# A change to a kernel

A Trainium2 kernel in raw Bass. Each change is traced through the code before it is run; then its result is given, and at the end why.

## The inputs

From the reference program:

~~~python
D_MODEL = 1024
BATCH = 1
SEQ = 512
DEPTH = 1
CHUNK = 64
EPS = 1e-6
A_HEADS = 8
A_HEAD_DIM = 64
A_WIDTH = A_HEADS * A_HEAD_DIM
A_LEFT_CHUNKS = 8
A_MAX_REL = 128
B_HEADS = 8
B_KEY_DIM = 64
B_VAL_DIM = 64
B_KWIDTH = B_HEADS * B_KEY_DIM
B_VWIDTH = B_HEADS * B_VAL_DIM
C_HEADS = 8
C_Q_RANK = 256
C_KV_RANK = 128
C_NOPE = 64
C_ROPE = 32
C_V = 64
C_WIDTH = C_HEADS * C_V
C_QBLOCK = 128
ROPE_BASE = 10000.0
N_BRANCH = 3
BRANCH_WIDTH = 512
D_FF = 4 * D_MODEL
IN_SPLIT_SIZES = (A_WIDTH, A_WIDTH, A_WIDTH,
                  B_KWIDTH, B_KWIDTH, B_VWIDTH, B_VWIDTH,
                  C_Q_RANK, C_KV_RANK, C_ROPE,
                  N_BRANCH * D_MODEL)
IN_COLS = sum(IN_SPLIT_SIZES)
DEPTH_2 = 2
HEAD_DIM = 64
N_FOX_HEADS = D_MODEL // (2 * HEAD_DIM)
N_RET_HEADS = D_MODEL // (2 * HEAD_DIM)
FOX_WIDTH = N_FOX_HEADS * HEAD_DIM
RET_WIDTH = N_RET_HEADS * HEAD_DIM
MIX_WIDTH = FOX_WIDTH + RET_WIDTH
D_FF_2 = -(-8 * D_MODEL // (3 * 128)) * 128
CONV_WIDTH = 3
def setup_inputs(seed=0):
    out = dict(first_inputs(seed))
    for name, value in second_inputs(seed + 1).items():
        if name != "x":
            out[name + "_2"] = value
    return out
def setup_inputs(seed=0):
    import zlib
    import numpy as np
    out = dict(_drawn_inputs(seed))
    spreads = {}
    factors = {'rel_bias': 8.766,
     'mla_q_norm_g': 7.885,
     'mla_kv_norm_g': 6.112,
     'forget_bias_2': 25.696,
     'conv_b_2': 8.0,
     'ple_norm_w_2': 5.489,
     'hgrn_norm_g': 6.527}
    for name, (base, spread) in spreads.items():
        noise = np.random.default_rng([zlib.crc32(name.encode()), seed]).standard_normal(out[name].shape)
        drawn = base * np.exp(spread * noise) if base else spread * noise
        out[name] = __import__('jax').numpy.asarray(drawn.astype(out[name].dtype))
    for name, factor in factors.items():
        out[name] = (out[name] * factor).astype(out[name].dtype)
    return out
~~~

## The kernel

This version passes the check below. Parts that the changes do not touch are left out, as marked.

~~~python
import numpy as np
import concourse.bass as bass
from concourse import mybir
F32 = mybir.dt.float32
F32R = mybir.dt.float32r
U32 = mybir.dt.uint32
I32 = mybir.dt.int32
ALU = mybir.AluOpType
ACT = mybir.ActivationFunctionType
AX = mybir.AxisListType
P = 128
T = 512
# ... lines 13 to 15 left out
HEADS = 8
PAIRS = HEADS // 2
HD = 64
# ... lines 19 to 27 left out
QR, KVR, NOPE, ROPE = 256, 128, 64, 32
QH = NOPE + ROPE
MASKED = -1.0e30
LEVELS = (0, 256, 128, 64, 32, 16, 8, 4, 2, 1)
LOOK = 2
N_A, N_B, N_MA, N_C, N_UP, N_MB, N_MC, N_O, N_FF = 0, 12, 28, 44, 48, 52, 68, 84, 92
# ... lines 34 to 44 left out
for _name, _n in [("one", 1), ("eps", 1), ("gn_eps", 1), ("inv_freq", 1), ("mix_g", KD), ("ffn_g", KD), ("q_g", 2), ("kv_g", 1),
                  ("hgrn_g", 1), ("lb", PAIRS), ("mid_g", KD), ("final_g", KD), ("mid_attn", KD), ("attn_w", LAYERS * KD), ("ffn_w", LAYERS * KD),
# ... lines 47 to 49 left out
def build(nc, dram, out):
# ... lines 51 to 54 left out
    def alias(name, base, shape, dt=F32, skip=0):
        return nc.alloc_sbuf_tensor_at(name, shape, dt, offset=offset[base] + skip)
# ... lines 57 to 63 left out
    y_lo = sb("y_lo", [P, 12, T], F32R)
    wa = sb("wa", [P, 8, T])
    wb = sb("wb", [P, 8, T])
    wv = sb("wv", [P, TT, T])
    qcur = sb("qcur", [P, 2, T])
    kcur = sb("kcur", [P, 2, T])
    vcur = sb("vcur", [P, TT, P])
    probs = sb("probs", [P, 2, T])
# ... lines 72 to 77 left out
    cols = sb("cols", [P, 20])
    rstd = sb("rstd", [P, T])
    c = {n: consts[:, i, :] for i, n in enumerate(CONSTS)}
    neg_max = [cols[:, 0:1], cols[:, 1:2]]
    prob_sum = [cols[:, 2:3], cols[:, 3:4]]
    inv_sum = [cols[:, 8:9], cols[:, 9:10]]
    lower, rest, ln_rest = cols[:, 4:8], cols[:, 10:14], cols[:, 16:20]
    merged_hi = alias("merged_hi", "wa", [P, KD, T], F32R)
    merged_lo = alias("merged_lo", "wb", [P, KD, T], F32R)
    positions = alias("positions", "vcur", [P, T], I32)
    tail = 8 * T * 4
    decay_tmp = alias("decay_tmp", "y_hi", [P, T], skip=tail)
    s_diag = alias("s_diag", "y_hi", [P, 2, TT, P], skip=tail)
# ... lines 91 to 97 stand in the diff
             [alias("s_ret2", "act_hi", [P, 1280]), alias("s_ret3", "act_hi", [P, 1280], skip=1280 * 4)]]
    decay_tile = [tab] + [alias(f"decay{p}", "act_lo", [P, 2, T], skip=(p - 1) * 2 * T * 4) for p in range(1, PAIRS)]
    v_ret = [vcur[:, :, :], kcur[:, 0, :].rearrange("p (t f) -> p t f", f=P)]
    s_off = (0, 512, 896, 1152)
    aug = slice(HD, HD + 2)
    padded = alias("padded", "tab", [P, T + 2])
    acc = nc.alloc_psum_tensor("acc", [P, 4, T], F32)
    sc = nc.alloc_psum_tensor("sc", [P, 2, T], F32)
    po = nc.alloc_psum_tensor("po", [P, T], F32)
    pt = nc.alloc_psum_tensor("pt", [P, T], F32)
    vstage = qcur[:, 1, :]
    rotated = wb[:, 1, :]
# ... lines 110 to 116 left out
    b_stat = [qcur[:, 0, :], qcur[:, 1, :], kcur[:, 0, :], kcur[:, 1, :]]
    lev_bank = [sc[:, 0, :], sc[:, 1, :], acc[:, 0, :], acc[:, 1, :]]
    cum_dram = nc.dram_tensor("cum_dram", (2, HEADS, T), F32).ap()
    def attn_tiles(l):
        return (y_hi, y_lo, 4) if l else (act_hi, act_lo, 0)
    def par(name, i=0, rows=P):
        first = PARAMS[name][0]
        if isinstance(i, int):
            return params[0:rows, first + i:first + i + 1]
        return params[0:rows, bass.ds(i + first, 1)]
    sems, starts = {}, {}
    def S(name, start=0):
        if name not in sems:
            sems[name] = nc.alloc_semaphore(name)
            if start:
                starts[name] = start
        assert starts.get(name, 0) == start, name
        return sems[name]
# ... lines 135 to 144 left out
    def settle(eng):
        eng.sem_inc(passed, 1)
# ... lines 147 to 149 left out
    n_levels = len(LEVELS)
    def level_bank(n, hh):
        return (po, pt)[hh][:, :] if n % 2 else sc[:, hh, :]
    def exponent_tile(n):
        return kcur[:, 1, :] if n % 2 else qcur[:, 1, :]
    def each_of_four(eng, body):
        with eng.Fori(0, 3) as i:
            body(i, False)
        body(3, True)
# ... lines 159 to 161 left out
    with block as blk:
        @blk.sync
        def _(sp):
            sp.wait_ge(started, 1)
            def load(src, layer, first, count):
# ... lines 167 to 171 left out
                if pairs:
                    with sp.Fori(0, pairs) as i:
# ... lines 174 to 200 left out
            sp.wait_ge(lo_done, N_PANELS + LOOK + 2)
        @blk.tensor
        def _(pe):
# ... lines 204 to 256 left out
            def softmax_pair(pair, scores_of, guest, shares, values=None, src=vstage, rope=None, ready=0):
# ... lines 258 to 281 left out
                at = 0
# ... lines 283 to 329 left out
            def scores_a(p):
                return lambda qt: head_scores(qt, False, True, wa[:, p, :], wa[:, p + 4, :])
            def scores_c(p):
                def scores(qt):
                    kw = (qt + 1) * P
                    cut = slice(qt * P, kw)
                    for hh in range(2):
                        rows = slice(HD * hh, HD * hh + HD)
                        nc.tensor.matmul(sc[:, hh, 0:kw], wa[rows, p, cut], wa[rows, p + 4, 0:kw],
                                         start=True, stop=False)
                    for hh in range(2):
                        at = HD * hh + ROPE * (p % 2)
                        rows = slice(at, at + ROPE)
                        nc.tensor.matmul(sc[:, hh, 0:kw], qcur[rows, p // 2, cut], kcur[rows, 0, 0:kw],
# ... lines 344 to 364 left out
            for p in range(PAIRS):
                pe.wait_ge(acc_free, N_A + 9 + p + 4)
                softmax_pair(p, scores_a(p), guest_panels(p * 4 + N_B, N_B), SHARES8, p, src=wv[:, p, :])
            pe.wait_ge(acc_free, N_MA + 4)
            pe.wait_ge(S("soft_y"), PAIRS)
            pe.wait_ge(S("b_qsilu"), PAIRS)
            def merge_group(first, base):
                def piece(i):
# ... lines 373 to 377 left out
                    if u == 2 and k == 0 and base == 4:
                        pe.wait_ge(S("b_y"), PAIRS)
# ... lines 380 to 393 left out
            with pe.Fori(0, PAIRS) as p:
                piece, at = merge_group(p * 4 + N_MA, 0), 0
                pe.wait_ge(S("b_values"), p + 1)
                transpose_values("b", p, pt, probs_t[:, 1, :])
                for v, half in enumerate(LEVELS):
                    if v:
                        pe.wait_ge(S("b_x", 1), p * 9 + (v + 1))
                        pe.wait_ge(S("b_x0"), p * 9 + v)
                    else:
                        pe.wait_ge(S("b_k"), p + 1)
                        pe.wait_ge(S("b_q"), p + 1)
# ... lines 405 to 410 stand in the diff
                        for hh in range(2):
                            rows = slice(HD * hh, HD * hh + HD)
                            if half == 0:
                                keys, queries = kcur[rows, 0, t * P:(t + 1) * P], tab[rows, 0, t * P:(t + 1) * P]
                            else:
                                q0 = 0 if half == 256 else t * w
                                keys, queries = tab[rows, v % 2, t * step:t * step + P], x_queries[rows, v % 2, q0:q0 + w]
                            last = nc.tensor.matmul(level_bank(v, hh)[:, t * w:(t + 1) * w], keys, queries,
                                                    start=True, stop=True)
                    last.then_inc(S("b_s", 1), 1)
                    for i in range(at, at + LEVEL_SHARES[v]):
                        piece(i)
                    at += LEVEL_SHARES[v]
                assert at == 24
                linear_outputs("b", p, hgrn_piece)
            pe.wait_ge(S("b_ofree", 1), PAIRS + 1)
            gemm(0, N_C, 2, KD, act_in)
            for p in range(PAIRS):
                head_mean("b_sq", p + 1, "b_mean", p, b_stat[p])
            def latent_sum(first, count):
                for k in range(first, first + count):
                    pe.wait_ge(S("c_sq"), k + 1)
                    last = nc.tensor.matmul(latent_bank[first // 2], c["ones"], wa[:, 4 + k, :],
# ... lines 434 to 436 left out
            gemm(0, N_C + 2, 1, KD, act_in)
            gemm(0, N_C + 3, 1, KD, act_in)
# ... lines 439 to 454 left out
            pe.wait_ge(S("b_rstd"), PAIRS)
# ... lines 456 to 460 left out
            for m, bank in enumerate((po, pt)):
                pe.wait_ge(S("c_qraw"), m + 1)
                nc.tensor.matmul(bank[:, :], c["rope"], qcur[:, m, :], start=True, stop=True).then_inc(S("c_rot"), 1)
# ... lines 464 to 466 left out
            for t in range(TT):
                cut = slice(t * P, (t + 1) * P)
                last = products(acc[:, t, :], (y_hi[:, 10, cut], y_lo[:, 10, cut]),
# ... lines 470 to 473 left out
            for p in range(PAIRS):
                pe.wait_ge(S("c_qr"), p // 2 + 1)
                softmax_pair(p + 4, scores_c(p), merge_group(p * 4 + N_MB, 4), SHARES6, ready=p * P)
            with pe.Fori(0, 4) as i:
                piece = merge_group(i * 4 + N_MC, 8)
                for j in range(24):
                    if j == 2 * KD:
                        pe.wait_ge(S("soft_y"), 2 * PAIRS)
# ... lines 482 to 485 left out
            with pe.Fori(0, 3) as i:
                gemm(i * 16, N_FF + 16, 8, KD, act_in)
                gemm(i * 16, N_FF + 24, 8, KD, y_in, (S("g_split"), i * 8 + 8))
            for l in range(LAYERS):
# ... lines 490 to 510 left out
                def scores_r(p):
# ... lines 512 to 515 left out
                    for u in range(8):
# ... lines 517 to 519 left out
                        nc.tensor.matmul(lev_bank[u % 4][:, 0:T - jt * P], wa[rows, p + 4, jt * P:(jt + 1) * P],
                                         wa[rows, p, jt * P:T], start=True, stop=True).then_inc(S("r_s"), 1)
                def outputs_r(p):
# ... lines 523 to 525 left out
                    for it in range(TT):
                        for jt in range(it + 1):
                            for hh in range(2):
                                rows = slice(HD * hh, HD * hh + HD)
                                at = s_off[jt] + (it - jt) * P
# ... lines 531 to 590 left out
        def _(act):
# ... lines 592 to 623 left out
            def ln_exp_table():
                nc.scalar.preload_act_table_set("natural_log_exp_and_others")
# ... lines 626 to 651 left out
            def softmax_pair(pair, guest, work=None, scale=1.0):
                unit0 = pair * 8
                def expo(u):
# ... lines 655 to 657 left out
                    nc.scalar.activation(probs[:, u % 2, 0:kw], sc[:, u % 2, 0:kw], ACT.Exp, bias=neg_max[u % 2],
# ... lines 659 to 673 left out
            def in_place(func, ready, done, k, tile, **kw):
                act.wait_ge(S(ready), k + 1)
                settle(act)
                nc.scalar.activation(tile, tile, func, **kw).then_inc(S(done), 1)
            ln_exp_table()
# ... lines 679 to 688 left out
            in_place(ACT.Exp, "b_lb", "b_lbexp", 0, lower)
            split_ahead(0, 0, N_A + 3, 6)
            for k in range(2):
                in_place(ACT.Sin, "c_angle", "c_sincos", k, sincos[:, k, :])
            ln_exp_table()
# ... lines 694 to 696 left out
            act.dma_start(tab[:, :, :], dram["bias"][0]).then_inc(S("a_bias"), 16)
            def pair_a(p, last):
                def gates_b(qt):
                    tmp = decay_tmp[:, :]
                    if qt == 3 and not last:
                        act.dma_start(tab[:, :, :], dram["bias"][p + 1]).then_inc(S("a_bias"), 16)
                    if qt == 1:
                        act.wait_ge(S("b_z"), p + 1)
                        settle(act)
                        nc.scalar.activation(tmp, tmp, ACT.Exp)
                        act.drain()
                        nc.scalar.activation(tmp, tmp, ACT.Ln, bias=par("one")).then_inc(S("b_softplus"), 1)
                    if qt == 2:
                        in_place(ACT.Exp, "b_neglog", "b_inv", p, tmp)
                    if qt == 3:
                        in_place(ACT.Ln, "b_mixed", "b_mixedlog", p, tmp)
                    if qt == 4:
                        in_place(ACT.Silu, "b_g", "b_gsilu", p, wb[:, p + 4, :])
                        nc.scalar.activation(wa[:, p, :], wa[:, p, :], ACT.Silu).then_inc(S("b_qsilu"), 1)
                        ln_exp_table()
                def weights(qt):
                    if qt < 4:
# ... lines 719 to 732 stand in the diff
                for n in range(1, n_levels):
                    h = LEVELS[n]
                    e0, e1 = halves(exponent_tile(n), h)
                    x0 = halves(tab[:, n % 2, :], h)[0]
                    act.wait_ge(S("b_d"), p * 9 + n)
                    act.wait_ge(S("b_s", 1), p * n_levels + max(n, 1))
                    nc.scalar.activation(x0, e0, ACT.Exp).then_inc(S("b_x0"), 1)
# ... lines 740 to 755 stand in the diff
            high(0, 0, N_C + LOOK)
            high(0, 0, N_C + LOOK + 1)
            for k in range(2):
                nc.scalar.copy(tab[:, k, :], sincos[:, k, :])
            act.drain().then_inc(S("c_sincos"), 1)
            def latent_square(k):
                act.wait_ge(S("c_raw"), k + 1)
                settle(act)
                nc.scalar.activation(wa[:, 4 + k, :], wv[:, k, :], ACT.Square).then_inc(S("c_sq"), 1)
            def latent_factor(k, scale):
                act.wait_ge(S("c_sum"), k + 1)
                dst = probs[:, k, :]
                nc.scalar.activation(dst, latent_bank[k], ACT.Ln, bias=par("eps"), scale=scale).then_inc(S("c_ln"), 1)
# ... lines 769 to 773 left out
            for p in range(PAIRS):
                act.wait_ge(S("b_mean"), p + 1)
                nc.scalar.activation(b_stat[p], mean_bank[p], ACT.Ln, bias=par("eps"))
            latent_factor(0, 1.0 / QR)
            for p in range(PAIRS):
# ... lines 779 to 789 left out
            evacuate_c(0, [(wa[:, h, :], acc[:, h, :], QH ** -0.5) for h in (2, 3)], "c_qn")
            high(0, 0, N_MB)
            act.wait_ge(S("b_y"), PAIRS)
            settle(act)
            evacuate_c(1, [(qcur[:, 0, :], po[:, :], 1.0)], "c_qraw")
            evacuate_c(1, [(qcur[:, 1, :], pt[:, :], 1.0)], "c_qraw")
            high(0, 0, N_MB + 1)
            evacuate_c(2, [(wa[:, 4 + h, :], acc[:, h, :], 1.0) for h in (2, 3)], "c_kn")
            act.wait_ge(S("c_kr"), 1)
            act.wait_ge(gemm_done, panel_done(N_UP + 3))
            settle(act)
# ... lines 801 to 803 left out
            with act.Fori(0, PAIRS) as p:
                def gates_and_weights(qt):
                    if qt != 3:
                        j = (0, 1, 2, 0, 3)[qt]
                        high(p * 2, p * 4, N_MB + LOOK + j, 512 if j < 2 else 1024)
                    if qt == 4:
                        for j in range(2):
                            in_place(ACT.Sigmoid, "m_z", "m_gate", p * 2 + (8 + j), tab[:, j, :])
                        ln_exp_table()
                softmax_pair(p + 4, gates_and_weights)
            def merge_c(i):
                for j in range(4):
                    high(i * 2, i * 4, N_MC + LOOK + j, 512 if j < 2 else 1024)
                    if j < 2:
                        in_place(ACT.Sigmoid, "m_z", "m_gate", i * 2 + (16 + j), probs[:, j, :])
# ... lines 819 to 822 left out
            with act.Fori(0, 4) as i:
                merge_c(i)
            ln_exp_table()
# ... lines 826 to 828 left out
            def hidden_chunk(i, last, skip=0):
                def four(ii, skip=0):
                    for j in range(4):
                        if j >= skip:
# ... lines 833 to 846 left out
            for l in range(LAYERS):
# ... lines 848 to 852 left out
                nc.scalar.activation(fl, fl, ACT.Ln, bias=par("one", rows=8)).then_inc(S("f_softplus"), 1)
                high(half, full, N_BLOCK1 + O_F + 2 + LOOK)
                act.wait_ge(S("f_cum"), l + 1)
                act.dma_start(cum_dram[0], wb[0:8, 6, :]).then_inc(S("cum_stored"), 16)
                act.dma_start(cum_dram[1], wb[0:8, 7, :]).then_inc(S("cum_stored"), 16)
# ... lines 858 to 860 left out
                def aug_rows(p):
                    act.dma_start(qcur[HD:HD + 1, :, :], cum_dram[0:1, bass.ds(p * 2, 2), :]).then_inc(S("f_aug"), 16)
                    act.dma_start(kcur[HD + 1:HD + 2, :, :], cum_dram[1:2, bass.ds(p * 2, 2), :]).then_inc(S("f_aug"), 16)
# ... lines 864 to 887 left out
                for p in range(PAIRS):
                    act.wait_ge(S("r_d"), l * 4 + (p + 1))
                    nc.scalar.activation(wb[:, p, :], wa[:, p, :], ACT.Square).then_inc(S("r_sq"), 1)
                for p in range(PAIRS):
                    act.wait_ge(S("r_var"), l * 4 + (p + 1))
                    factor(wb[:, p, :], ret_bank[p], 1.0, "gn_eps").then_inc(S("r_rstd"), 1)
# ... lines 894 to 926 left out
                for m in range(KD):
# ... lines 928 to 934 left out
                    nc.scalar.copy(wa[:, m, :], acc[:, (O_PLE + m) % 4, :]).then_inc(S("e_free"), 1)
# ... lines 936 to 956 left out
            for k in (0, 1, 6, 2, 3, 7, 4, 5):
                act.wait_ge(S("out_ready" if k < 6 else "out_ready_too"), k + 1 if k < 6 else k - 5)
                act.dma_start(out[k * P:(k + 1) * P, :], wb[:, k, :]).then_inc(S("out_stored"), 16)
            act.wait_ge(S("out_stored"), 16 * KD)
        @blk.vector
        def _(dve):
# ... lines 963 to 980 left out
            def add_to_x(layer, first, normed=None):
                def one(n, slot, i):
                    dve.wait_ge(gemm_done, panel_done(n))
                    v.tensor_tensor(x[:, i, :], x[:, i, :], acc[:, slot, :], ALU.add).then_inc(acc_free, 1)
# ... lines 985 to 992 left out
            def low_of_tile(name, k, src, hi, lo):
                dve.wait_ge(S(name + "_hi"), k + 1)
                v.tensor_tensor(lo, src, hi, ALU.subtract).then_inc(S(name + "_split"), 1)
# ... lines 996 to 999 left out
            def norm_tile(r, k, odd, gains, i0=0, dst=(act_hi, act_lo, 0)):
                if gains:
                    dve.wait_ge(S("norm_hi"), r * 8 + k + 1)
                    hi, lo = (half[:, dst[2] + k, :] for half in dst[0:2])
                    v.scalar_tensor_tensor(lo, x[:, k, :], par(gains, i0 + k), hi,
                                           ALU.mult, ALU.subtract).then_inc(S("norm_split"), 1)
# ... lines 1006 to 1012 left out
            def split_here(src, tile, done):
                v.tensor_copy(y_hi[:, tile, :], src)
                dve.drain()
                v.tensor_tensor(y_lo[:, tile, :], src, y_hi[:, tile, :], ALU.subtract).then_inc(S(done), 1)
# ... lines 1017 to 1071 left out
            lb = params[:, PARAMS["lb"][0]:PARAMS["lb"][0] + PAIRS]
            v.tensor_tensor(lower, lb, lb, ALU.subtract).then_inc(S("b_lb"), 1)
# ... lines 1074 to 1085 left out
            v.tensor_tensor(lower, lower, lower, ALU.subtract)
            dve.drain()
            v.tensor_scalar(rest, lower, -1.0, 1.0, ALU.mult, ALU.add).then_inc(S("b_rest"), 1)
            dve.wait_ge(S("norm_rstd"), 1)
            for i in range(4):
                dve.wait_ge(gemm_done, panel_done(N_A + i))
                v.scalar_tensor_tensor(wa[:, i, :], acc[:, (N_A + i) % 4, :], HD ** -0.5, rstd[:, :],
# ... lines 1093 to 1104 left out
            v.tensor_scalar(turn, ang, 1.0 / two_pi, magic, ALU.mult, ALU.add)
            dve.drain()
            v.tensor_scalar(turn, turn, magic, None, ALU.subtract)
            dve.drain()
            for part in (c1, c2, c3):
                v.scalar_tensor_tensor(ang, turn, -part, ang, ALU.mult, ALU.add)
# ... lines 1111 to 1113 left out
            v.tensor_scalar(ang, ang, 0.5 * np.pi, None, ALU.add)
# ... lines 1115 to 1117 left out
            v.tensor_tensor(ang, ang, turn, ALU.add)
            dve.drain()
            v.tensor_scalar(sincos[:, 1, :], ang, pi, -pi, ALU.min, ALU.max).then_inc(S("c_angle"), 1)
            evacuate(0, N_A + 4, 4, lambda i: wa[:, i + 4, :])
            evacuate(0, N_A + 8, 4, lambda i: wv[:, i, :])
            def pair_a(p, last):
# ... lines 1124 to 1126 left out
                def gates_b(qt):
                    n = p * 4 + N_B
                    z, key, tmp, less = wb[:, p, :], wa[:, p + 4, :], decay_tmp[:, :], kcur[:, 0, :]
# ... lines 1130 to 1133 left out
                    if qt == 2:
                        dve.wait_ge(S("b_softplus"), p + 1)
                        v.scalar_tensor_tensor(less, z, 0.0, tmp, ALU.max, ALU.add)
                        v.scalar_tensor_tensor(z, z, 0.0, tmp, ALU.min, ALU.subtract)
                        dve.drain()
                        v.tensor_scalar(tmp, z, -1.0, 40.0, ALU.mult, ALU.min).then_inc(S("b_neglog"), 1)
                    if qt == 3:
                        dve.wait_ge(S("b_inv"), p + 1)
                        v.tensor_scalar(tmp, tmp, cols[:, bass.ds(p + 4, 1)], cols[:, bass.ds(p + 10, 1)],
                                        ALU.mult, ALU.add).then_inc(S("b_mixed"), 1)
                        v.tensor_copy(key, less)
                        guest(n + 1, (N_B + 1) % 4, wa[:, p, :])
                        guest(n + 2, (N_B + 2) % 4, wv[:, p, :])
                    if qt == 4:
# ... lines 1148 to 1175 stand in the diff
                    dve.wait_ge(S("b_e"), p * 9 + n)
                    e1, q1 = halves(exponent_tile(n), h)[1], halves(wa[:, p, :], h)[1]
                    v.tensor_tensor(x_queries[:, n % 2, :].rearrange("p (b h) -> p b h", h=h), e1, q1, ALU.mult)
                    dve.drain().then_inc(S("b_x", 1), 1)
                def collect(n):
                    h = LEVELS[n]
                    dve.wait_ge(S("b_s", 1), p * n_levels + (n + 2))
                    settle(dve)
                    if h == 0:
                        ident = c["ident"].rearrange("p (o i) -> p o i", o=1).broadcast_to([P, TT, P])
                    elif h < P:
                        mask = masks[:, n - 3, :].bitcast(U32).rearrange("p (o b h) -> p o b h", o=1, h=h)
                    for hh in range(2):
                        bank = level_bank(n, hh)
                        if h == 0:
                            last = v.tensor_tensor(s_diag[:, hh, :, :], bank.rearrange("p (t i) -> p t i", i=P), ident, ALU.mult)
                        elif h == 256:
                            last = v.tensor_copy(s_256[:, hh, :, :], bank.rearrange("p (i q) -> p i q", i=2))
                        elif h == P:
                            last = v.tensor_copy(s_128[:, hh, :, :], bank[:, 0:256].rearrange("p (t i) -> p t i", i=P))
                        else:
                            dst = s_diag[:, hh, :, :].rearrange("p t (b two h) -> p t b two h", two=2, h=h)
# ... lines 1198 to 1226 stand in the diff
            evacuate(0, N_C + 1, 1, lambda i: wv[:, 1, :], "c_raw")
            def latent_normed(k, gain, factor):
                t = wv[:, k, :]
                v.scalar_tensor_tensor(t, t, gain, probs[:, factor, :], ALU.mult, ALU.mult)
                dve.drain()
                split_here(t, 8 + k, "cn_split")
            def head_norms_b(pairs):
                for p in pairs:
                    dve.wait_ge(S("b_rstd"), p + 1)
                    t = wb[:, p, :]
                    v.tensor_tensor(t, wb[:, p + 4, :], b_stat[p], ALU.mult)
# ... lines 1238 to 1242 left out
            evacuate(0, N_C + 2, 1, lambda i: wv[:, 2, :], "c_raw")
            head_norms_b((0, 1))
            evacuate(0, N_C + 3, 1, lambda i: wv[:, 3, :], "c_rotin")
# ... lines 1246 to 1250 left out
            for h in range(2):
                last = v.tensor_scalar(wa[:, h, :], acc[:, h, :], QH ** -0.5, None, ALU.mult)
# ... lines 1253 to 1260 left out
            v.tensor_tensor(key, key, turned_key, ALU.add).then_inc(S("c_kr"), 1)
            dve.wait_ge(gemm_done, panel_done(N_UP + 2))
            for h in range(2):
                last = v.tensor_copy(wa[:, 4 + h, :], acc[:, h, :])
            last.then_inc(S("c_kn"), 1)
            for m, rot in enumerate((po, pt)):
                query, turned_query = qcur[:, m, :], probs_t[:, m, :]
                dve.wait_ge(S("c_rot"), m + 2)
                settle(dve)
# ... lines 1270 to 1272 left out
                v.tensor_tensor(query, query, turned_query, ALU.add).then_inc(S("c_qr"), 1)
            def pair_c(p, last):
                def gates(qt):
                    if qt in (2, 3):
                        j = qt - 2
                        guest(p * 4 + (N_MB + j), j, tab[:, j, :], "m_z")
                softmax_pair(p + 4, p + 8, work=gates)
                for j in range(2):
                    term, total = tab[:, j, :], x[:, p * 2 + j, :]
                    dve.wait_ge(S("m_gate"), p * 2 + (9 + j))
# ... lines 1283 to 1285 left out
                    v.tensor_tensor(total, total, term, ALU.add)
            each_of_four(dve, pair_c)
            with dve.Fori(0, 4) as i:
                for b in range(2):
                    guest(i * 4 + (N_MC + b), b, probs[:, b, :], "m_z")
                for b in range(2):
                    m = i * 2 + b
                    term, total = probs[:, b, :], probs_t[:, 1, :]
                    dve.wait_ge(S("m_gate"), m + 17)
# ... lines 1295 to 1297 left out
                    v.tensor_tensor(total, x[:, m, :], term, ALU.add)
# ... lines 1299 to 1303 left out
            def hidden_chunk(i, last):
                def relu_squared(n, slot, j):
# ... lines 1306 to 1309 left out
                    v.tensor_tensor(probs[:, 0, :], probs[:, 1, :], probs[:, 1, :], ALU.mult).then_inc(S("g_h"), 1)
# ... lines 1311 to 1326 left out
            for l in range(LAYERS):
# ... lines 1328 to 1369 left out
                def pair_f(p, last):
                    def projections_r(qt):
# ... lines 1372 to 1377 left out
                        def turned(j):
# ... lines 1379 to 1383 left out
                            v.tensor_tensor(t, t, tmp, ALU.add).then_inc(S("r_rotused"), 1)
# ... lines 1385 to 1399 left out
                def decayed(p):
                    pair = l * 4 + p
                    dve.wait_ge(S("r_vt"), pair + 1)
                    v.tensor_copy(v_ret[p % 2], acc[:, 2, :].rearrange("p (t f) -> p t f", f=P)).then_inc(S("r_v"), 1)
                    dve.wait_ge(S(f"decay_loaded{p}"), l * 16 + 16)
                    for u in range(8):
                        jt, hh = divmod(u, 2)
                        w = T - jt * P
                        dve.wait_ge(S("r_s"), pair * 8 + (u + 1))
                        v.tensor_tensor(s_ret[p % 2][hh][:, s_off[jt]:s_off[jt] + w], lev_bank[u % 4][:, 0:w],
                                        decay_tile[p][:, hh, 0:w], ALU.mult).then_inc(S("r_sfree", 4), 1)
                    dve.drain().then_inc(S("r_st", 1), 1)
# ... lines 1412 to 1421 left out
                for p in range(PAIRS):
                    dve.wait_ge(S("r_mean"), l * 4 + (p + 1))
                    v.tensor_tensor(wa[:, p, :], wa[:, p, :], ret_bank[p], ALU.subtract).then_inc(S("r_d"), 1)
# ... lines 1425 to 1441 left out
                for ch, tiles in enumerate(CHUNKS2):
                    first = N_BLOCK1 + O_FFN[ch]
                    with dve.Fori(0, tiles // 2) as i:
                        for j in range(2):
# ... lines 1446 to 1453 left out
                            v.tensor_scalar(conv, padded[:, 0:T], par("conv_w", tile * 3), par("conv_b", tile),
                                            ALU.mult, ALU.add)
                            dve.drain()
                            v.scalar_tensor_tensor(conv, padded[:, 1:T + 1], par("conv_w", tile * 3 + 1), conv,
                                                   ALU.mult, ALU.add)
                            dve.drain()
                            v.scalar_tensor_tensor(conv, padded[:, 2:T + 2], par("conv_w", tile * 3 + 2), conv,
                                                   ALU.mult, ALU.add).then_inc(S("h_conv"), 1)
# ... lines 1462 to 1465 left out
                            v.tensor_tensor(probs[:, 0, :], acc[:, (slot + 1) % 4, :], probs_t[:, 1, :],
                                            ALU.mult).then_inc(acc_free, 1)
                            dve.drain().then_inc(S("h_h"), 1)
                            low_of_tile("h", tile, probs[:, 0, :], y_hi[:, y_tile, :], y_lo[:, y_tile, :])
                    add_to_x(layer, first + 2 * tiles, (l * 3 + 4, "ple_w", l * KD) if ch == 2 else None)
                    if ch == 0:
                        for k in range(2):
                            dve.wait_ge(S("e_hi"), l * 2 + (k + 1))
                            v.tensor_tensor(y_lo[:, 8 + k, :], wv[:, k, :], y_hi[:, 8 + k, :],
                                            ALU.subtract).then_inc(S("e_split"), 1)
                    done += tiles
                dve.wait_ge(S("norm_rstd"), l * 3 + 5)
                settle(dve)
                dve.wait_ge(S("e_free"), l * 8 + 8)
                settle(dve)
                norm_start()
                def gate_panel(j):
                    guest(layer + (N_BLOCK1 + O_GATE + j), (O_GATE + j) % 4, wb[:, j, :], "e_g")
                gate_panel(0)
                for j in range(KD):
                    gate = wb[:, j, :]
                    dve.wait_ge(S("e_gate"), l * 8 + (j + 1))
                    settle(dve)
                    v.tensor_tensor(gate, gate, wa[:, j, :], ALU.mult)
                    dve.drain()
                    v.tensor_tensor(x[:, j, :], x[:, j, :], gate, ALU.add)
# ... lines 1492 to 1503 left out
            for k in range(6):
                v.tensor_tensor(wb[:, k, :], wb[:, k, :], last_rstd, ALU.mult).then_inc(S("out_ready"), 1)
        @blk.gpsimd
        def _(pool):
# ... lines 1508 to 1510 left out
            def low(n, slot, width=1024):
                pool.wait_ge(hi_done, n + 1)
                for at in range(0, width, 256):
                    cut = slice(at, at + 256)
                    last = nc.gpsimd.tensor_tensor(w_lo[:, slot, cut], raw[:, slot % 2, cut], w_hi[:, slot, cut],
                                                   ALU.subtract)
                last.then_inc(lo_done, 1)
            def lows(first, count, widths=(1024,) * 4):
                with pool.Fori(0, count // 4) as i:
                    for j in range(4):
                        low(i * 4 + (first + j), (first + j) % 4, widths[(first + j) % 4])
# ... lines 1522 to 1534 stand in the diff
                    settle(pool)
                    nc.gpsimd.tensor_tensor(e0, mid, k0, ALU.subtract)
# ... lines 1537 to 1545 stand in the diff
            lows(N_O, N_PANELS + LOOK - N_O)
            pool.wait_ge(S("last_rstd"), 1)
            for k in range(6, KD):
                nc.gpsimd.tensor_tensor(wb[:, k, :], wb[:, k, :], rstd[:, :], ALU.mult).then_inc(S("out_ready_too"), 1)
def constant_arrays():
    i = np.arange(P)
    k, q = i[:, None], i[None, :]
# ... lines 1553 to 1577 left out
    decay = decay.reshape(PAIRS, 2, P, T).transpose(0, 2, 1, 3).astype(np.float32)
# ... lines 1579 to 1592 left out
def lay_out(a):
# ... lines 1594 to 1613 left out
    for l in range(LAYERS):
# ... lines 1615 to 1618 left out
        both = np.stack([feature_panels(up[:, :FF2]), feature_panels(up[:, FF2:])], 1)
        wide, narrow, at = [], [], 0
        for tiles in CHUNKS2:
            part = [both[at:at + tiles].reshape(-1, P, 1024), feature_panels(down[at * P:(at + tiles) * P])]
# ... lines 1623 to 1672 left out
~~~

## The check

Each version is built for the chip and then run in the instruction-level simulator with its race detector on. The run must end, and the outputs must be finite and agree with the reference within bounds. A version can fail by a data race, a semaphore race, a deadlock, NaN or inf, wrong values, a read of memory that it has not written, or a refusal by the build. The simulator fills memory that was never written with NaN and refuses most reads of bytes that still belong to an earlier tile. The race detector takes semaphore waits and drains, with what follows from them, as order. Queue order serves between TensorE's matmuls and transposes, except in the row-tile case below; on another engine it does not order a compute instruction's write after an earlier compute instruction's read, whatever the distance. It also counts as data races, when nothing orders them, two engines on one PSUM bank and 32-partition quadrant, reads included; two matmuls from different row tiles of one tiling mode into one bank and quadrant; and two Pool instructions in which different Q7 cores both read or both write the same 16 partitions, the cores being counted from each operand's start partition. A wait on an engine's compute instruction covers its earlier compute instructions. Most reads of SBUF or PSUM bytes last written under another tensor's name are refused, padding included.

## Change 1, to the kernel above

~~~diff
--- before.py
+++ after.py
@@ -91,7 +91,8 @@
     s_256 = alias("s_256", "y_hi", [P, 2, 2, 256], skip=tail + 2 * T * 4)
     s_128 = alias("s_128", "y_lo", [P, 2, 2, P], skip=tail)
     cums = alias("cums", "y_lo", [P, 3, T], skip=tail + T * 4)
-    resets = alias("resets", "probs", [P, 2, T])
+    key_256 = alias("key_256", "y_lo", [P, T], skip=4 * T * 4)
+    resets = x[:, 6:8, :]
     sincos = alias("sincos", "y_lo", [P, 2, T], skip=6 * T * 4)
     x_queries = alias("x_queries", "probs_t", [P, 2, T // 2])
     s_ret = [[alias("s_ret0", "y_hi", [P, 1280], skip=tail), alias("s_ret1", "y_lo", [P, 1280], skip=tail)],
@@ -405,6 +406,7 @@
                     pe.wait_ge(S("b_sfree", 1), p * n_levels + max(v, 1))
                     if v == 1:
                         pe.wait_ge(S("b_ofree", 1), p + 1)
+                        pe.wait_ge(S("b_v"), p + 1)
                     n_cuts, w = (TT, P) if half == 0 else (2, 256) if half == 256 else (2, P) if half == P else (TT, HD)
                     step = P if half in (0, 256) else 2 * w
                     for t in range(n_cuts):
@@ -719,14 +721,17 @@
                         high(p * 2, p * 4, N_B + LOOK + qt)
                 softmax_pair(p, weights, gates_b, -1.0)
             each_of_four(act, pair_a)
-            def stage_b(p, wait=True):
+            def key_b(p):
                 nc.scalar.activation(kcur[:, 0, :], wa[:, p + 4, :], ACT.Exp, scale=-1.0,
-                                     bias=cols[:, 16 + p:17 + p] if isinstance(p, int) else cols[:, bass.ds(p + 16, 1)]
-                                     ).then_inc(S("b_k"), 1)
+                                     bias=cols[:, 16 + p:17 + p]).then_inc(S("b_k"), 1)
+            def values_b(p):
                 nc.scalar.copy(probs_t[:, 1, :], wv[:, p, :]).then_inc(S("b_values"), 1)
-                if wait:
-                    act.wait_ge(S("b_s", 1), p * n_levels)
+            def queries_b(p):
                 nc.scalar.copy(tab[:, 0, :], wa[:, p, :]).then_inc(S("b_q"), 1)
+            def gates_a(p):
+                for j in range(2):
+                    in_place(ACT.Sigmoid, "m_z", "m_gate", p * 2 + j, x[:, p * 2 + j, :])
+                ln_exp_table()
             def pair_b(p, last):
                 def weights(j):
                     high(p * 2, p * 4, N_MA + LOOK + j, 512 if j < 2 else 1024)
@@ -740,16 +745,24 @@
                     cum = {256: 2, 128: 1, 64: 0}
                     src = halves(cums[:, cum[h], :], h)[1] if h in cum else e1
                     nc.scalar.activation(e1, src, ACT.Exp).then_inc(S("b_e"), 1)
+                    if n == 2 and p:
+                        gates_a(p - 1)
                     if n in (2, 3, 6, 8):
                         weights((2, 3, 6, 8).index(n))
+                    if n == 5 and not last:
+                        key_b(p + 1)
+                    if n == 6 and not last:
+                        values_b(p + 1)
                 if not last:
-                    stage_b(p + 1)
-                for j in range(2):
-                    in_place(ACT.Sigmoid, "m_z", "m_gate", p * 2 + j, x[:, p * 2 + j, :])
-                ln_exp_table()
+                    act.wait_ge(S("b_s", 1), p * n_levels + 10)
+                    queries_b(p + 1)
             act.wait_ge(S("soft_pv", 1), 4 * PAIRS + 1)
-            stage_b(0, False)
-            each_of_four(act, pair_b)
+            key_b(0)
+            values_b(0)
+            queries_b(0)
+            for p in range(PAIRS):
+                pair_b(p, p == PAIRS - 1)
+            gates_a(PAIRS - 1)
             act.wait_ge(S("b_ofree", 1), PAIRS + 1)
             for p in range(PAIRS):
                 nc.scalar.activation(b_stat[p], wb[:, p, :], ACT.Square).then_inc(S("b_sq"), 1)
@@ -1148,28 +1161,35 @@
                         dve.wait_ge(S("b_mixedlog"), p + 1)
                         v.tensor_tensor(z, z, tmp, ALU.add)
                         guest(n + 3, (N_B + 3) % 4, wb[:, p + 4, :], "b_g")
+                    if last and qt == 1:
+                        scan_b(0, 2, 256)
+                        scan_b(0, 1, 128)
+                    if last and qt == 2:
+                        key_256_b(0)
+                        chunks_b(0)
                 softmax_pair(p, p, p, gates_b, None, True)
-            each_of_four(dve, pair_a)
+            def scan_b(p, i, h):
+                for at in range(0, T, h):
+                    v.tensor_tensor_scan(cums[:, i, at:at + h], resets[:, 1, at:at + h], wb[:, p, at:at + h],
+                                         0.0, ALU.mult, ALU.add)
+            def key_256_b(p):
+                dve.drain()
+                v.scalar_tensor_tensor(key_256[:, :], cums[:, 2, :], cols[:, 16 + p:17 + p], wa[:, p + 4, :],
+                                       ALU.subtract, ALU.add)
+                dve.drain().then_inc(S("b_cum_wide"), 1)
+            def chunks_b(p):
+                v.tensor_tensor_scan(cums[:, 0, :], resets[:, 0, :], wb[:, p, :], 0.0, ALU.mult, ALU.add)
+                dve.drain()
+                v.scalar_tensor_tensor(qcur[:, 0, :], cums[:, 0, :], cols[:, 16 + p:17 + p], wa[:, p + 4, :],
+                                       ALU.subtract, ALU.add)
+                dve.drain().then_inc(S("b_cum"), 1)
             v.memset(resets[:, :, :], 1.0)
             dve.drain()
             v.memset(resets[:, 0, :].rearrange("p (b h) -> p b h", h=CHUNK)[:, :, 0:1], 0.0)
-            dve.wait_ge(S("b_qsilu"), 4)
             dve.wait_ge(S("b_lnrest"), 1)
             dve.drain()
-            def stage_b(p):
-                z, minus_log_key = wb[:, p, :], wa[:, p + 4, :]
-                log_rest = cols[:, 16 + p:17 + p] if isinstance(p, int) else cols[:, bass.ds(p + 16, 1)]
-                v.tensor_tensor_scan(cums[:, 0, :], resets[:, 0, :], z, 0.0, ALU.mult, ALU.add)
-                for i, h in ((1, 128), (2, 256)):
-                    for at in range(0, T, h):
-                        v.tensor_tensor_scan(cums[:, i, at:at + h], resets[:, 1, at:at + h], wb[:, p, at:at + h],
-                                             0.0, ALU.mult, ALU.add)
-                dve.drain()
-                v.scalar_tensor_tensor(qcur[:, 0, :], cums[:, 0, :], log_rest, minus_log_key, ALU.subtract, ALU.add)
-                dve.wait_ge(S("b_k"), p + 1)
-                settle(dve)
-                v.scalar_tensor_tensor(minus_log_key, cums[:, 2, :], log_rest, minus_log_key, ALU.subtract, ALU.add)
-                dve.drain().then_inc(S("b_cum"), 1)
+            each_of_four(dve, pair_a)
+            dve.wait_ge(S("b_qsilu"), 4)
             def pair_b(p, last):
                 def decayed(n):
                     h = LEVELS[n]
@@ -1198,29 +1218,48 @@
                             src = bank[:, 0:256].rearrange("p (t b h) -> p t b h", t=TT, h=h)
                             last = v.copy_predicated(dst[:, :, :, 1, :], mask.broadcast_to([P, TT, P // (2 * h), h]), src)
                     last.then_inc(S("b_sfree", 1), 1)
+                decayed(1)
+                if p:
+                    output_b(p - 1)
                 copy_values("b", p, pt[:, :])
-                for n in range(1, n_levels):
+                collect(0)
+                decayed(2)
+                collect(1)
+                if p:
+                    totals_a(p - 1)
+                for n in range(3, n_levels):
                     decayed(n)
                     collect(n - 1)
                     if n in (3, 6):
                         j = n // 3 - 1
                         guest(p * 4 + (N_MA + j), j, x[:, p * 2 + j, :], "m_z")
+                    if n == 4 and not last:
+                        scan_b(p + 1, 2, 256)
+                    if n == 5 and not last:
+                        scan_b(p + 1, 1, 128)
+                    if n == 7 and not last:
+                        key_256_b(p + 1)
                 dve.drain()
                 collect(n_levels - 1)
                 dve.drain().then_inc(S("b_st", 1), 1)
                 if not last:
-                    stage_b(p + 1)
+                    chunks_b(p + 1)
+            def totals_a(p):
                 for j in range(2):
                     total = x[:, p * 2 + j, :]
                     dve.wait_ge(S("m_gate"), p * 2 + (j + 1))
                     dve.wait_ge(gemm_done, panel_done(p * 4 + (N_MA + 2 + j)))
+                    settle(dve)
                     v.tensor_tensor(total, acc[:, 2 + j, :], total, ALU.mult).then_inc(acc_free, 1)
+            def output_b(p):
                 dve.wait_ge(S("b_pv"), p + 1)
                 settle(dve)
                 v.tensor_copy(wb[:, p, :], po[:, :])
                 dve.drain().then_inc(S("b_ofree", 1), 1)
-            stage_b(0)
-            each_of_four(dve, pair_b)
+            for p in range(PAIRS):
+                pair_b(p, p == PAIRS - 1)
+            output_b(PAIRS - 1)
+            totals_a(PAIRS - 1)
             for p in range(PAIRS):
                 v.scalar_tensor_tensor(wb[:, p + 4, :], wb[:, p, :], par("hgrn_g"), wb[:, p + 4, :], ALU.mult, ALU.mult)
             evacuate(0, N_C, 1, lambda i: wv[:, 0, :], "c_raw")
@@ -1522,13 +1561,14 @@
                 for n in range(first + count // 4 * 4, first + count):
                     low(n, n % 4, widths[n % 4])
             lows(0, N_MA + LOOK)
-            with pool.Fori(0, PAIRS) as p:
-                pool.wait_ge(S("b_cum"), p + 1)
-                settle(pool)
+            for p in range(PAIRS):
+                pool.wait_ge(S("b_cum_wide"), p + 1)
                 for n in range(1, n_levels):
+                    if n == 3:
+                        pool.wait_ge(S("b_cum"), p + 1)
                     h = LEVELS[n]
                     cum = cums[:, {256: 2, 128: 1}.get(h, 0), :]
-                    cum_key = wa[:, p + 4, :] if h >= P else qcur[:, 0, :]
+                    cum_key = key_256[:, :] if h >= P else qcur[:, 0, :]
                     (e0, e1), (c0, c1), k0 = halves(exponent_tile(n), h), halves(cum, h), halves(cum_key, h)[0]
                     mid = c0[:, :, h - 1:h].broadcast_to([P, T // (2 * h), h])
                     pool.wait_ge(S("b_x", 1), p * 9 + (max(n - 2, 0) + 1))
@@ -1537,9 +1577,13 @@
                     if h < HD:
                         nc.gpsimd.tensor_tensor(e1, c1, mid, ALU.subtract)
                     pool.drain().then_inc(S("b_d"), 1)
-                    if n in (2, 4, 6, 9):
-                        j = (2, 4, 6, 9).index(n)
+                    if n in (2, 4, 6):
+                        j = (2, 4, 6).index(n)
                         low(p * 4 + (N_MA + LOOK + j), (N_MA + LOOK + j) % 4, 512 if j < 2 else 1024)
+                    if n == 1 and p:
+                        m = p * 4 + (N_MA + LOOK - 1)
+                        low(m, m % 4)
+            low(N_C + LOOK - 1, (N_C + LOOK - 1) % 4)
             for n in range(N_C + LOOK, N_MB):
                 low(n, n % 4, 1024 if n <= N_UP else 512)
             lows(N_MB, N_O - N_MB, (1024, 1024, 512, 512))
~~~

### Trace

1. Hunks in order.
 - Aliases: `key_256` is new at y_lo tile 4; `resets` moves from `probs` to `x[:, 6:8, :]`.
 - PE: level 1 also waits `b_v`, before it writes po/pt.
 - ACT: `stage_b` splits into `key_b` (kcur 0), `values_b` (probs_t 1) and `queries_b` (tab 0). Keys go at n=5, values at n=6. Gates of pair p-1 go at n=2 of pair p. The loop is unrolled.
 - DVE: the memset of resets precedes `pair_a`. Pair 0 scans run inside the last `pair_a` at qt 1 and 2. `scan_b`, `key_256_b`, `chunks_b` are split; `b_cum_wide` is new.
 - DVE `pair_b`: `output_b` and `totals_a` of pair p-1 move into pair p; scans for p+1 go at n=4, 5, 7 and the end.
 - Pool: waits `b_cum_wide` at the start and `b_cum` at n=3; the fourth `low` moves to n=1 of the next pair, plus one trailing `low`.

2. Bytes. `cums` is y_lo tiles 9 to 11, `s_128` lies in tile 8, `sincos` is tiles 6 and 7, and `key_256` (skip 4*T*4, one tile) is exactly tile 4. Branch A writes y tiles 0 to 3 (`softmax_pair(p, p, ...)`), and PE's first merge group has base 0. Can tile 4 be overwritten while Pool reads it? Branch B's split comes after `output_b(3)`, behind all levels; it closes. `key_256` is written by `key_256_b` before `b_cum_wide`, under its own name.

3. resets in x. Is x[6:8] live? `norm_tile` read x before the branch A panels; DVE waited `norm_sq` for ACT's last read, and drains separate its own reads from the memset. The passing code already overwrites x with `guest(..., x[:, p * 2 + j, :], "m_z")`, so the residual is not held there at that stage. The two memsets have a drain between them and another follows before `pair_a`. Rows 6 and 7 are overwritten by the guests of p=3 at n=3 and n=6; the last scan using resets is `chunks_b(3)` at the end of p=2, which drains. Closed.

4. Moved wait on `b_lnrest` before `pair_a`: can ACT be behind DVE there? ACT's printed `gates_b`, `weights` and the whole stage after it hold no `b_lnrest` increment, and `key_b(0)` reads cols 16 right after `pair_a`. The increment therefore sits in left-out lines before `each_of_four(act, pair_a)`. No cycle shows.

5. Last `pair_a`. `scan_b(0, 2, 256)` reads wb[:,0], finished at qt 4 of pair 0; `key_256_b(0)` reads wa[:,4], written at qt 3 of pair 0. Pair 3 writes wb[:,3], wa[:,7], wa[:,3] and wb[:,7], so nothing collides. `chunks_b(0)` writes qcur 0; the printed A scores use wa, values use wv, and `less` is kcur 0. The internals of DVE's `softmax_pair` are left out. The functions are defined before `each_of_four(dve, pair_a)` now runs.

6. Pool can now start n=1 while pair 3 still runs, writing kcur 1 and then qcur 1. `vstage` is qcur 1, but A passes `src=wv[:, p, :]`. ACT follows only after `soft_pv` reaches 17, which is 1+16, so every bias read of tab has ended before x0 goes into tab 1. Closed on the printed lines.

7. Reuse of cums. At pair p, DVE's `scan_b(p+1, 2)` is at n=4, after `decayed(4)` waited `b_e` at 9p+4. ACT's increment 4 follows its own reads of cums 2, 1, 0 at n=1, 2, 3 and its wait on Pool's `b_d` 9p+4. Pool's n=1 and n=2 reads of cums and `key_256` are thus ordered before the writes at n=4, 5, 7. `chunks_b(p+1)` comes after `decayed(9)`, so after Pool's n=9 reads of cums 0 and qcur 0. RAW inside each helper has its drain; `key_256_b` drains first, which also covers cums 1.

8. Pool ahead of its partner. For p+1, n=1 waits `b_x` at 9(p+1)+1, which with start 1 means all nine `decayed` of p; kcur 1 (n=9) and qcur 1 (n=8) are then free. At n=3 the wait is one `decayed` of the new pair, right for kcur 1. `b_cum` is met by `chunks_b`, before DVE's next `decayed(1)`. No cycle.

9. ACT moves. `key_b(p+1)` at n=5: ACT waited `b_s` 10p+5, so levels 0 to 3 are done and level 0's read of kcur 0 with them. `values_b` at n=6: PE's transpose of probs_t 1 precedes level 0 on its queue. x_queries covers only probs_t 0 (2*256 floats). `queries_b(p+1)` waits 10p+10, i.e. levels 0 to 8; level 8 is the last reader of tab 0, and level 9 uses tab 1. wa[:, p+5] is no longer overwritten by DVE, so the lost wait on `b_k` in DVE protects nothing.

10. PSUM. `decayed(1)` of p now runs before `output_b(p-1)`, so could level 1 overwrite po? PE waits `b_ofree` p+1 (start 1, plus p outputs) and `b_v` p+1 for pt. Level 0 uses sc only. The transpose into pt follows `linear_outputs` of p-1 on PE, itself behind the last collect. The name `b_v` should be the increment of the left-out `copy_values("b", ...)`, as `r_v` is for its sibling. `copy_values` follows `output_b(p-1)`, whose `b_pv` wait ends reads of vcur; `collect(0)` rewrites s_diag only after the same wait. `decayed(1)` writes x_queries 1, last read by level 9 of p-1, which `collect(9)` waited for.

11. acc_free order. Was: guest, guest, total, total per pair. Now totals of p-1 come after `collect(1)` of p, before the guest at n=3: same global order. Panel 4p+30 needs acc_free 4p+27, i.e. the first delayed total. That total needs level 1 of p, `m_gate` 2p-1 from ACT at n=2, and panels of p-1. Could PE stall first? Only if the share after level 0 passed 16 of 24 pieces over ten levels; LEVEL_SHARES is left out, and such a share would be odd. ACT's n=2 needs only level 0. The gates' `m_z` inputs were produced in p-1. Banks 2 and 3 are read while PE fills 0 and 1.

12. Pool lows. p=1, n=1: m=4+28+1=33, the old p=0 j=3 (28+2+3), slot 1, width 1024; trailing 45 = 12+28+5. Its `hi_done` comes from ACT's n=8 of the previous pair. ACT's `high(4p+31)` at n=3 shares raw slot 1 and needs low 4p+29, now done at Pool n=1 of p, before ACT n=2 could even receive `b_d`. PE's panel 4p+29 waits on Pool n=1, which does not depend on PE in pair p. No cycle.

13. Tail. `output_b(3)` makes `b_ofree` 5, releasing PE and ACT; `gates_a(3)` precedes ACT's wait, so `totals_a(3)` gets `m_gate` 8. PE's gemm 44 needs acc_free 41, gemm 46 needs 43: both come. ACT squares wb after 5. The settled order holds.

14. Weighing. No fault follows from the printed lines. The riskiest new access is level 1's write of po/pt while DVE still owes the old output and value copies, closed by `b_ofree` and `pe.wait_ge(S("b_v"), p + 1)`. The remaining doubt lies in left-out lines: scratch in `softmax_pair` (qcur 0, kcur 1) and LEVEL_SHARES. The expected result is a pass.

Verdict before the run: it passes the check (chance of passing: 77 in 100).

### Result

The version passed the check. It also gave the right result on a Trainium2 chip.

## Why change 1 passed

A near version failed with a data race:

~~~text
PsumBankConflict: PSUM bank conflict (core 0): PE WRITE(pt) and the earlier DVE READ(pt) both use PSUM bank 7, partitions 0-31, and nothing orders them: the earlier instruction is DVE instruction #248 and engine PE is only synchronized with DVE instructions through #247.
Prior Instruction I-12603 : DVE TensorCopy wait:S[b_vt]>=1 out=[dt.float32@vcur_set:[[512, 128], [1, 512]]] in=[dt.float32@pt_set:[[512, 128], [1, 512]]]  update:S[b_v]++1
[cut]
~~~

From that version to this one:

~~~diff
--- before.py
+++ after.py
@@ -407,4 +407,5 @@
                     if v == 1:
                         pe.wait_ge(S("b_ofree", 1), p + 1)
+                        pe.wait_ge(S("b_v"), p + 1)
                     n_cuts, w = (TT, P) if half == 0 else (2, 256) if half == 256 else (2, P) if half == P else (TT, HD)
                     step = P if half in (0, 256) else 2 * w
~~~

The riskiest spot is bank `pt` at the start of each pair. PE transposes the values into `pt` and DVE's `copy_values("b", p, pt[:, :])` reads them out. Level 1 then writes `pt` again, since `level_bank` gives `(po, pt)[hh]` for odd levels.

Before the change, `copy_values` came ahead of `decayed(1)` on DVE, so the `b_x` increment that PE awaits for level 1 also covered the copy. The change puts `decayed(1)` and `output_b(p - 1)` first. `b_x` then says nothing about the copy. `b_ofree` covers only the earlier read of `po`, and for p = 0 its start value meets it.

The new `pe.wait_ge(S("b_v"), p + 1)` restores the order. The near version differs only by lacking it. Its message names exactly this pair: a PE write of `pt` against DVE instruction #248, a TensorCopy from `pt` with `update:S[b_v]++1`, while PE is synchronized only through #247.

The rule comes from the message and the check's text: two engines on one bank and quadrant need an order. The Trainium skill's PSUM page makes it real on the chip, where such accesses raise `PSUM_COLLISION`.

The other moves keep their order through, among others, `b_cum_wide`, `b_cum` at n == 3, and the `b_x`, `b_e` and `b_s` counts. This version also gave the right result on a chip; the near version on a chip: not run.

The trace in hindsight. Step 10 decided it: it put the risk at level 1's write and closed it with `b_ofree` and `b_v`. Recounted: `b_s` at 10p+5 with start 1 covers levels 0 to 3, `b_x` at 9(p+1)+1 covers all nine of pair p, and the delayed lows are 33, 37, 41 and 45. Step 10 inferred `b_v` from its sibling `r_v`; the message confirms it with `update:S[b_v]++1`. Step 4 (`b_lnrest`), step 5 (`softmax_pair` internals) and step 11 (LEVEL_SHARES) rested on left-out lines. The pass settles that none of them deadlocks or races in this build.

To carry over. When a consumer's copy out of a PSUM bank moves behind the instruction whose semaphore used to cover it, check that the next writer of that bank waits on an increment that covers the copy, such as its own or one of a later compute instruction or drain of that engine, including in the first trip, where start values meet other waits.
